# A change to a kernel

A Trainium2 kernel in raw Bass. Each change is traced through the code before it is run; then its result is given, and at the end why.

## The inputs

From the reference program:

~~~python
D_MODEL = 1024
BATCH = 1
SEQ = 512
DEPTH = 1
N_META = 16
BLOCK_Q = 128
RMS_EPS = 1e-6
MLA_HEADS = 16
MLA_Q_RANK = 256
MLA_KV_RANK = 128
MLA_NOPE_DIM = 64
MLA_ROPE_DIM = 32
MLA_V_DIM = 64
MLA_WIDTH = MLA_HEADS * MLA_V_DIM
MLA_SCALE = 1.0 / math.sqrt(MLA_NOPE_DIM + MLA_ROPE_DIM)
ROPE_THETA = 10000.0
FOX_HEADS = 16
FOX_HEAD_DIM = 64
FOX_WIDTH = FOX_HEADS * FOX_HEAD_DIM
FOX_SCALE = 1.0 / math.sqrt(FOX_HEAD_DIM)
IN_SPLITS = (MLA_Q_RANK, MLA_KV_RANK, MLA_ROPE_DIM, MLA_WIDTH,
             FOX_WIDTH, FOX_WIDTH, FOX_WIDTH, FOX_HEADS, FOX_WIDTH,
             D_MODEL, D_MODEL)
IN_WIDTH = sum(IN_SPLITS)
DEPTH_2 = 2
EPS = 1e-6
CONV_WIDTH = 3
A_HEADS = 8
A_HEAD_DIM = 64
A_WIDTH = A_HEADS * A_HEAD_DIM
POOL_WINDOWS = (2, 4, 8, 16)
B_GROUPS = len(POOL_WINDOWS)
B_GROUP_DIM = 128
B_WIDTH = B_GROUPS * B_GROUP_DIM
EVEN_IN = 3 * A_WIDTH + B_WIDTH
EVEN_MIX = A_WIDTH + B_WIDTH
CHUNK = 128
C_HEADS = 8
C_HEAD_DIM = 128
C_WIDTH = C_HEADS * C_HEAD_DIM
def setup_inputs(seed=0):
    out = dict(first_inputs(seed))
    for name, value in second_inputs(seed + 1).items():
        if name != "x":
            out[name + "_2"] = value
    return out
def setup_inputs(seed=0):
    import zlib
    import numpy as np
    out = dict(_drawn_inputs(seed))
    spreads = {}
    factors = {'sgu_norm_2': 4.754, 'b_spatial_2': 3.314, 'b_conv_ffn_2': 6.063}
    for name, (base, spread) in spreads.items():
        noise = np.random.default_rng([zlib.crc32(name.encode()), seed]).standard_normal(out[name].shape)
        drawn = base * np.exp(spread * noise) if base else spread * noise
        out[name] = __import__('jax').numpy.asarray(drawn.astype(out[name].dtype))
    for name, factor in factors.items():
        out[name] = (out[name] * factor).astype(out[name].dtype)
    return out
~~~

## The kernel

This version passes the check below. Parts that the changes do not touch are left out, as marked.

~~~python
from contextlib import ExitStack
import math
import numpy as np
import concourse.bass as bass
from concourse import mybir
F32 = mybir.dt.float32
F32R = mybir.dt.float32r
ACT = mybir.ActivationFunctionType
ALU = mybir.AluOpType
AX = mybir.AxisListType
P = 128
D = 1024
KT = D // P
SEQ = 512
META = 16
LEN = SEQ + META
NQ = SEQ // P
EPS = 1e-6
HEADS = 16
PAIRS = HEADS // 2
STEPS = 2 * PAIRS
NOPE, ROPE = 64, 32
HD = 64
# ... lines 24 to 39 left out
GROUPS = 4
DFF = 2816
FT = DFF // P
DOWN = (8, 8, 6)
C_HEADS = 8
UNIT = KT * P
VEC_ROWS = (("pre_g", 8), ("q_g", 2), ("kv_g", 1), ("post_g", 8), ("mix_g", 16), ("ffn_g", 16),
# ... lines 47 to 52 stand in the diff
        if n == name:
            return at + k
        at += rows
# ... lines 56 to 78 left out
KINDS, FIRST = plan_units()
def hybrid_blocks_kernel(nc, a, rope_t, consts, out):
    forget_dram = nc.dram_tensor("forget_rows", [2, HEADS, 2, LEN], F32, kind="Internal").ap()
    with ExitStack() as ctx:
        def sb(name, shape, dt=F32):
            return ctx.enter_context(nc.sbuf_tensor(name, shape, dt))
        sems = {}
        def sem(name):
            if name not in sems:
                sems[name] = ctx.enter_context(nc.semaphore(name))
            return sems[name]
        ps = ctx.enter_context(nc.psum_tensor("ps", [P, 8 * 512], F32))
        def bank(b, lo=0, hi=512, rows=slice(0, P)):
            return ps[rows, b * 512 + lo:b * 512 + hi]
# ... lines 93 to 99 stand in the diff
        ident_r = sb("ident_r", [P, P], F32R)
        mask_r = sb("mask_r", [P, P], F32R)
        ones = sb("ones", [P, P])
        vec = sb("vec", [P, N_VEC + 2 * FFN_ROWS])
        st = sb("stats", [P, 64])
        ident = cst[:, 0:128]
        triu = cst[:, 256:384]
        inv_count = cst[:, 384:400]
        def view(t, at, *dims):
            n = math.prod(dims)
            v = t[:, at:at + n]
            if len(dims) == 2:
                v = v.rearrange("p (a b) -> p a b", a=dims[0])
            elif len(dims) == 3:
                v = v.rearrange("p (a b c) -> p a b c", a=dims[0], b=dims[1])
# ... lines 115 to 122 stand in the diff
        p_m, at = view(ra, at, 2, SEQ)
        cq_r, at = view(ra, at, 2, 2, SEQ)
        ckv_r, at = view(ra, at, 2, LEN)
        o_r, _ = view(ra, 0, 16, 2, SEQ)
        mix_r, at = view(ra, 0, KT, 2, SEQ)
        pool_r, _ = view(ra, at, GROUPS, 2, SEQ)
        vs_r, at = view(ra, at, NQ, 2, D)
# ... lines 130 to 138 stand in the diff
        acc, at = view(tmp, at, 1, SEQ)
        sq, at = view(tmp, at, 2, SEQ)
        rest = at
        xin, _ = view(tmp, rest, 2, D)
        res_t, _ = view(tmp, rest + 2048, 2, SEQ)
        gfin, _ = view(tmp, rest + 2048, 1, D)
        sig, _ = view(tmp, rest, 4, SEQ)
        gpad, at = view(tmp, rest - 0, 2, 516)
        cnv, at = view(tmp, at, 2, SEQ)
        hid, at = view(tmp, at, 1, SEQ)
        cpad, at = view(tmp, rest, 1, 516)
        ecv, at = view(tmp, at, 1, SEQ)
        zpad, at = view(tmp, at, 2, 8 + SEQ)
        zf, at = view(tmp, at, 1, SEQ)
        wst, at = view(tmp, rest, 1, D)
        bbc, at = view(tmp, at, 1, D)
        odt, at = view(tmp, at, 2, SEQ)
# ... lines 156 to 162 left out
        HI, LO = 0, 1
        PASSES = ((HI, HI), (HI, LO), (LO, HI))
# ... lines 165 to 185 left out
        def num(c, i=0, k=0):
            return c + i * k if k else c
        def w_load(sp, c, parts, i=0, k=0):
            if c >= 2 or k:
                sp.wait_ge(sem("w_lo"), num(c, i, k) - 1)
# ... lines 191 to 210 left out
        def w_hi(act, c, i=0, k=0, kind=None):
            if c >= len(KINDS):
                return
            kind = kind or KINDS[c]
            half = k // 2
            act.wait_ge(sem(f"w_load{c % 2}"), 32 * (c // 2 + 1) + (i * (32 * half) if k else 0))
            if c >= 2:
                act.wait_ge(sem("w_used"), num(c, i, k) - 1)
            pieces = split_pairs(kind, raw[:, c % 2, :], wsp[:, c % 2, HI, :])
            for n, (src, dst) in enumerate(pieces):
                ins = act.copy(dst, src)
            ins.then_inc(sem("w_hi"), 1)
        def w_lo(dve, c, i=0, k=0, kind=None):
            if c >= len(KINDS):
                return
            kind = kind or KINDS[c]
            dve.wait_ge(sem("w_hi"), num(c, i, k) + 1)
            src = split_pairs(kind, raw[:, c % 2, :], wsp[:, c % 2, HI, :])
            dst = split_pairs(kind, raw[:, c % 2, :], wsp[:, c % 2, LO, :])
            for (r, hi), (_, lo) in zip(src, dst):
                ins = dve.tensor_tensor(lo, r, hi, ALU.subtract)
            ins.then_inc(sem("w_lo"), 1)
        def w_ready(pe, c, i=0, k=0):
            pe.wait_ge(sem("w_lo"), num(c, i, k) + 1)
        def w_tile(c, part, k, width=P):
            return wsp[:, c % 2, part, k * P:k * P + width]
        def panel(dram, col, rows=KT, row0=0):
            halves = [(rows // 2, rows), (0, rows // 2)]
            out_ = []
            for lo, hi in halves:
                src = dram[(row0 + lo) * P:(row0 + hi) * P, bass.ds(col, P)] if not isinstance(col, int) \
# ... lines 242 to 245 left out
        def product(pe, out_ap, c, moving, ks=range(KT), start=True, stop=True, n0=0):
            last = None
            total = [(k, ws, ms) for k in ks for ws, ms in PASSES]
            for n, (k, ws, ms) in enumerate(total):
                last = pe.matmul(out_ap, w_tile(c, ws, k - n0), moving(k, ms),
                                 start=start and n == 0, stop=stop and n == len(total) - 1,
                                 skip_group_check=True)
            return last
        def u_real(k, part):
            return u[:, k, part, META:LEN]
        def u_meta(k, part):
            return u[:, k, part, 0:META]
        PRO = FIRST["pro"]
        nat = big.rearrange("p a b -> p (a b)")[:, 0:5 * D].rearrange("p (t d) -> p t d", t=5)
# ... lines 260 to 271 stand in the diff
        kro = bigf[:, 6 * LEN:9 * LEN].rearrange("p (t n) -> p t n", t=3)
        fbias = st[0:HEADS, 63:64]
        def dma_prologue(sp):
# ... lines 275 to 279 left out
            rows = 0
            for name, n in VEC_ROWS:
                src = {"pre_g": a["pre_norm_g"], "q_g": a["mla_q_norm_g"], "kv_g": a["mla_kv_norm_g"],
# ... lines 283 to 303 left out
                sp.dma_start(forget_dram[s], forget_r[:, s].bitcast(F32)).then_inc(sem("forget_out"), 16)
        def act_prologue(act):
# ... lines 306 to 313 left out
            act.copy(ident_r[:], ident).then_inc(sem("cst_r"), 1)
            act.copy(mask_r[:], cst[:, 128:256]).then_inc(sem("cst_r"), 1)
# ... lines 316 to 335 left out
            act.activation(fe, fe, ACT.Ln, bias=1.0).then_inc(sem("f_act"), 1)
            for s in range(2):
# ... lines 338 to 345 stand in the diff
            act.activation(ksq[:, 0, 0:META], bank(7, 32, 48), ACT.Square).then_inc(sem("c_sq"), 1)
            w_hi(act, PRO + 4)
# ... lines 348 to 352 left out
            act.copy(ckv_r[:, HI, :], kn).then_inc(sem("c_hi"), 1)
            w_hi(act, PRO + 5)
            for t in range(2):
                act.wait_ge(sem("w_used"), PRO + 4 + t)
# ... lines 357 to 359 left out
            for t in range(2):
                act.wait_ge(sem("c_n"), 2 + t)
                act.copy(cq_r[:, t, HI, :], kn[:, 0:SEQ]).then_inc(sem("c_hi"), 1)
        def pool_prologue(pool):
            pool.memset(ones[:], 1.0).then_inc(sem("ones"), 1)
            pool.memset(v_t.bitcast(F32), 0.0)
            pool.memset(v_m.bitcast(F32), 0.0).then_inc(sem("pads"), 1)
            pool.wait_ge(sem("vec"), 1)
            pool.memset(prob_m, 0.0).then_inc(sem("pads"), 1)
        def dve_prologue(dve):
# ... lines 370 to 390 left out
            for k in range(KT):
# ... lines 392 to 395 left out
                dve.scalar_tensor_tensor(out=u[:, k, LO, 0:META], in0=bank(b + 1, 0, META),
                                         scalar=vcol("pre_g", k), in1=u[:, k, HI, 0:META],
                                         op0=ALU.mult, op1=ALU.subtract).then_inc(sem("u_lo"), 1)
            w_lo(dve, PRO + 2)
            w_lo(dve, PRO + 3)
            dve.wait_ge(sem("w_used"), PRO + 1)
# ... lines 402 to 411 left out
            dve.tensor_tensor_scan(fx, ones[0:HEADS, 0:1].to_broadcast([HEADS, LEN]), fm, 0.0, ALU.mult, ALU.add).then_inc(sem("f_dve"), 1)
# ... lines 413 to 415 left out
            for s in range(2):
                dve.wait_ge(sem("forget_hi"), s + 1)
# ... lines 418 to 424 stand in the diff
                ins = dve.tensor_tensor(kro[64:96, s, 0:META], bank(7, 16, 32, rows=rows),
                                        rope_s[64:96, s, 0:META], ALU.mult)
            ins.then_inc(sem("kpe_t"), 1)
# ... lines 428 to 435 stand in the diff
            dve.reciprocal(krs[:, 0, :], krs[:, 0, :]).then_inc(sem("c_rs"), 1)
            dve.wait_ge(sem("c_rs"), 1)
            dve.scalar_tensor_tensor(out=kn[:, META:LEN], in0=bank(2), scalar=vcol("kv_g"), in1=krs[:, 0, META:LEN],
# ... lines 439 to 442 left out
            dve.tensor_tensor(ckv_r[:, LO, :], kn, ckv_r[:, HI, :], ALU.subtract).then_inc(sem("c_lo"), 1)
# ... lines 444 to 454 left out
        def pe_prologue(pe):
# ... lines 456 to 473 left out
            for j in range(3):
# ... lines 475 to 478 left out
                product(pe, bank(j), PRO + j, u_real).then_inc(sem("w_used"), 1)
            pe.wait_ge(sem("ones"), 1)
            w_ready(pe, PRO + 3)
            product(pe, bank(3), PRO + 3, u_real).then_inc(sem("w_used"), 1)
# ... lines 483 to 486 left out
            product(pe, bank(4), PRO + 4, u_real).then_inc(sem("w_used"), 1)
# ... lines 488 to 491 left out
            ins.then_inc(sem("c_sum"), 1)
        def n_real(b):
# ... lines 494 to 503 stand in the diff
                pe.wait_ge(sem("k_split"), pr + 1)
                if fox:
                    pe.wait_ge(sem("rows"), 32 * (pr - PAIRS) + 32)
                else:
                    pe.wait_ge(sem("kpe_lo"), 1)
# ... lines 509 to 529 stand in the diff
                                   prob[:, b % 2, base + j * P:base + (j + 1) * P], ident)
            ins.then_inc(sem("transposed"), 1)
# ... lines 532 to 537 left out
        def pe_values(pe, pr, hh):
            pe.wait_ge(sem("p_split"), 8 * pr + 4 * hh + 4)
            if hh == 0:
                pe.wait_ge(sem("v_split"), pr + 1)
# ... lines 542 to 547 left out
            if hh == 1:
                pe.wait_ge(sem("pm_split"), pr + 1)
# ... lines 550 to 552 left out
                ins.then_inc(sem("values"), 1)
        def mla_q(pe, c, hh):
            for n, (k, ws, ms) in enumerate([(k, ws, ms) for k in range(2) for ws, ms in PASSES]):
                g = 2 * k + hh
                ins = pe.matmul(bank(hh), wsp[:, c % 2, ws, g * P:(g + 1) * P], cq_r[:, k, ms, :],
                                start=n == 0, stop=n == 5)
# ... lines 559 to 582 stand in the diff
                for n, (ws, ms) in enumerate(PASSES):
                    pe.matmul(bank(2), wk[ws], ckv_r[:, ms, META:LEN], start=n == 0, stop=n == 2)
# ... lines 585 to 659 stand in the diff
                act.wait_ge(sem("transposed"), 8 * pr + b - 1)
            act.activation(prob[:, b % 2, 512 - n_real(b):LEN], ps[:, s_cols(b)], ACT.Exp, bias=neg[:, b:b + 1],
                           scale=FOX_SCALE if fox else MLA_SCALE, accum_out=rs[:, b:b + 1]) \
                .then_inc(sem("exped"), 1)
        def p_views(b):
            hh, i = divmod(b, NQ)
            src = bank(B_T, 0, (i + 1) * P).rearrange("p (j n) -> p j n", n=P)
            hi, lo = (p_t[:, hh, part * NQ:part * NQ + i + 1, i * P:(i + 1) * P] for part in range(2))
            return src, hi, lo
        def act_p(act, pr, b):
            act.wait_ge(sem("transposed"), 8 * pr + b + 1)
            if not (isinstance(pr, int) and pr == 0):
                act.wait_ge(sem("values"), pr)
            src, hi, _ = p_views(b)
            act.copy(hi, src).then_inc(sem("p_hi"), 1)
        def act_z(act, s, c, kk=0, i=0):
# ... lines 676 to 745 stand in the diff
                act.copy(p_m[0:48, HI, :], bank(B_T, rows=slice(0, 48))).then_inc(sem("pm_hi"), 1)
            if gemm:
                act_v(act, s, c, gemm, kk, i)
        def dve_max(dve, pr, b, fox):
            dve.wait_ge(sem("scores"), 8 * pr + b + 1)
            dve.reduce_max(mx[:, b:b + 1], ps[:, s_cols(b)], AX.X).then_inc(sem("maxed"), 1)
# ... lines 752 to 754 left out
        def dve_norm(dve, pr, b):
            hh, i = divmod(b, NQ)
# ... lines 757 to 759 left out
            if b == 0:
                dve.wait_ge(sem("pads"), 2)
# ... lines 762 to 767 left out
        def dve_p(dve, pr, b):
            dve.wait_ge(sem("p_hi"), 8 * pr + b + 1)
            src, hi, lo = p_views(b)
            dve.tensor_tensor(lo, src, hi, ALU.subtract).then_inc(sem("p_split"), 1)
        def dve_rotate(dve, s):
            dve.wait_ge(sem("q_done"), s + 1)
            if isinstance(s, int) and s == 0:
                dve.wait_ge(sem("vec"), 1)
# ... lines 776 to 822 stand in the diff
                dve.tensor_tensor(p_m[0:48, LO, :], bank(B_T, rows=slice(0, 48)), p_m[0:48, HI, :], ALU.subtract) \
                    .then_inc(sem("pm_split"), 1)
                dve.wait_ge(sem("values"), pr + 1)
                z = big[:, idx(pr), :]
# ... lines 827 to 861 stand in the diff
                if not isinstance(s, int):
                    at_ = tuple(sp.snap(x) for x in at_)
# ... lines 864 to 869 left out
            def fox(g, c, kk, i):
# ... lines 871 to 873 left out
            c0, c8 = FIRST[("attn", 0)], FIRST[("attn", PAIRS)]
# ... lines 875 to 901 left out
                    product(pe, bank(j), c, moving).then_inc(sem("w_used"), 1)
# ... lines 903 to 910 left out
                    act.wait_ge(sem("w_used"), MIX + j + 1 + 4 * n)
# ... lines 912 to 915 left out
                act.wait_ge(sem("w_used"), MIX + 3 + 4 * n)
                w_hi(act, MIX + 4, n, 4, "full")
                act.wait_ge(sem("w_used"), MIX + 4 + 4 * n)
# ... lines 919 to 931 left out
                    dve.wait_ge(sem("w_used"), MIX + j + 3 + 4 * n)
# ... lines 933 to 959 left out
                        product(pe, bank(j), c0 + j, moving).then_inc(sem("w_used"), 1)
# ... lines 961 to 966 left out
                                .then_inc(sem("w_used"), 1)
# ... lines 968 to 994 left out
                        act.wait_ge(sem("w_used"), num(c, i, 2 * per) + 1)
# ... lines 996 to 1023 left out
                    dve.wait_ge(sem("w_used"), num(c0 + per * j + per - 1, i, 2 * per) + 1)
# ... lines 1025 to 1083 left out
                product(pe, bank(n % 4), OUT + n, u_real).then_inc(sem("w_used"), 1)
# ... lines 1085 to 1122 left out
                dve.wait_ge(sem("w_used"), OUT + n + 1)
# ... lines 1124 to 1156 left out
                    product(pe, bank(j), EV + 4 * g + j, u_real).then_inc(sem("w_used"), 1)
# ... lines 1158 to 1186 left out
                    act.wait_ge(sem("w_used"), FIRST["pool"] + 1)
# ... lines 1188 to 1205 left out
                dve.wait_ge(sem("w_used"), c + 1)
# ... lines 1207 to 1211 left out
                dve.wait_ge(sem("w_used"), c + 2)
# ... lines 1213 to 1222 left out
                dve.wait_ge(sem("w_used"), c + 3)
# ... lines 1224 to 1229 left out
                dve.wait_ge(sem("w_used"), c + 4)
# ... lines 1231 to 1273 left out
                    product(pe, bank(j), c0 + j, u_real).then_inc(sem("w_used"), 1)
# ... lines 1275 to 1284 left out
                    act.wait_ge(sem("w_used"), num(c, i, 4) + 1)
# ... lines 1286 to 1294 left out
                    act.wait_ge(sem("w_used"), num(c + 1, i, 4) + 1)
# ... lines 1296 to 1316 left out
                    dve.wait_ge(sem("w_used"), num(c, i, 4) + 1)
# ... lines 1318 to 1331 left out
                    dve.wait_ge(sem("w_used"), num(c + 1, i, 4) + 1)
# ... lines 1333 to 1372 left out
                ins.then_inc(sem("w_used"), 1)
# ... lines 1374 to 1378 left out
                product(pe, bank(n % 4), OU + n, u_real).then_inc(sem("w_used"), 1)
# ... lines 1380 to 1395 left out
                act.wait_ge(sem("w_used"), OV + n + 1)
# ... lines 1397 to 1408 left out
                act.wait_ge(sem("w_used"), OU + n + 1)
# ... lines 1410 to 1452 left out
                dve.wait_ge(sem("w_used"), OU + n + 1)
# ... lines 1454 to 1525 left out
        def dve_final(dve):
            dve_stats(dve, "down1", bc=False, tok=True)
            dve.wait_ge(sem("gf_in"), 16)
            for n in range(2 * NQ):
# ... lines 1530 to 1532 left out
                dve.tensor_tensor(o, o, gfin[:, 0, half * 512:(half + 1) * 512], ALU.mult).then_inc(sem("fin"), 1)
# ... lines 1534 to 1539 left out
        def _(sp):
# ... lines 1541 to 1552 left out
            load_residual(sp, ("down", 1), a["w_ffn_down_2"][1])
            load_final(sp)
# ... lines 1555 to 1563 stand in the diff
            pool_ffn(pool, 0, "eo")
            pool_squares(pool, "down0")
# ... lines 1566 to 1569 left out
        def _(act):
# ... lines 1571 to 1584 left out
        def _(dve):
# ... lines 1586 to 1597 left out
            dve_final(dve)
# ... lines 1599 to 1605 stand in the diff
            pe_residual(pe, "even_out", mix_tiles, before_even_out, "eo")
            pe_ffn(pe, 0, "eo")
            pe_residual(pe, ("down", 0), a_tiles, lambda e: e.wait_ge(sem("ffn_a_lo"), FT), "down0")
# ... lines 1609 to 1611 left out
            pe_residual(pe, ("down", 1), a_tiles, lambda e: e.wait_ge(sem("ffn_a_lo"), 2 * FT), "down1")
            pe_final(pe)
def rope_tables():
    half = ROPE // 2
# ... lines 1616 to 1619 left out
def constant_tables():
    i = np.arange(P)
    ident = np.eye(P, dtype=np.float32)
# ... lines 1623 to 1631 left out
def kernel(**inputs):
# ... lines 1633 to 1636 left out
    def declare(name, array):
        arrays[f"in_{name}_dram"] = array
        return nc.dram_tensor(f"in_{name}_dram", array.shape, mybir.dt.from_np(array.dtype),
# ... lines 1640 to 1648 left out
~~~

## The check

Each version is built for the chip and then run in the instruction-level simulator with its race detector on. The run must end, and the outputs must be finite and agree with the reference within bounds. A version can fail by a data race, a semaphore race, a deadlock, NaN or inf, wrong values, a read of memory that it has not written, or a refusal by the build. The simulator fills memory that was never written with NaN and refuses most reads of bytes that still belong to an earlier tile.

## Change 1, to the kernel above

~~~diff
--- before.py
+++ after.py
@@ -47,6 +47,8 @@
             ("pool_scale", 4), ("sgu_g", 8), ("conv_a", 12))
 FFN_ROWS = 4 * FT
 B_S, B_T, B_O, B_META = 4, 6, 7, 3
+V_META = 256
+ARENA = 2 * 2 * 2 * SEQ + 2 * 2 * 2 * LEN + 4 * NQ * P + 2 * P + 4 * NQ * SEQ + 2 * SEQ + 4 * SEQ + 2 * LEN
 def vec_column(name, k=0):
     at = 0
     for n, rows in VEC_ROWS:
@@ -93,7 +95,7 @@
         raw = sb("w_raw", [P, 2, UNIT])
         wsp = sb("w_split", [P, 2, 2, UNIT], F32R)
         u = sb("u", [P, KT, 2, LEN], F32R)
-        ra = sb("arena_r", [P, FT * 2 * SEQ], F32R)
+        ra = sb("arena_r", [P, ARENA], F32R)
         big = sb("big", [P, 16, SEQ])
         tmp = sb("tmp", [P, 5120])
         cst = sb("cst", [P, 400])
@@ -115,8 +117,8 @@
             elif len(dims) == 4:
                 v = v.rearrange("p (a b c d) -> p a b c d", a=dims[0], b=dims[1], c=dims[2])
             return v, at + n
-        q_t, at = view(ra, 0, 2, 2, SEQ)
-        k_t, at = view(ra, at, 2, 2, LEN)
+        q_t, at = view(ra, 0, 4, 2, SEQ)
+        k_t, at = view(ra, at, 4, 2, LEN)
         v_t, at = view(ra, at, 2, NQ, 2, P)
         v_m, at = view(ra, at, 2, P)
         p_t, at = view(ra, at, 2, 2 * NQ, SEQ)
@@ -130,9 +132,9 @@
         ws_r, _ = view(ra, at, 2, 2, D)
         a_r, _ = view(ra, 0, FT, 2, SEQ)
         prob, at = view(tmp, 0, 2, LEN)
+        v_f, _ = view(tmp, at, 1, LEN)
         rot, at = view(tmp, at, 2, SEQ)
-        rt1, at = view(tmp, at, 1, SEQ)
-        rt2, at = view(tmp, at, 1, SEQ)
+        rt, at = view(tmp, at, 2, SEQ)
         prob_m, at = view(tmp, at, NQ, P)
         rope_s, at = view(tmp, at, 2, LEN)
         rbc, at = view(tmp, 0, 1, SEQ)
@@ -260,12 +262,10 @@
         junk = big.rearrange("p a b -> p (a b)")[:, 5 * D:6 * D]
         stage = tmp[:, 0:3 * P].rearrange("p (s n) -> p s n", s=3)
         w_in = a["w_in"][0]
-        lf = big[0:16, 12, :].rearrange("p n -> p n")
         bigf = big.rearrange("p a b -> p (a b)")
         pf = [bigf[:, 6 * D + j * 528:6 * D + (j + 1) * 528] for j in range(3)]
         fx, fe, fm = (t[0:HEADS, :] for t in pf)
         forget_r = ra[0:HEADS, 0:4 * LEN].rearrange("p (s j n) -> p s j n", s=2, j=2)
-        kp1 = rt1[64:96, 0, :]
         ksq = bigf[:, 0:3 * LEN].rearrange("p (t n) -> p t n", t=3)
         krs = bigf[:, 3 * LEN:5 * LEN].rearrange("p (t n) -> p t n", t=2)
         kn = bigf[:, 5 * LEN:6 * LEN]
@@ -338,8 +338,9 @@
                 act.wait_ge(sem("f_cum"), s + 1)
                 act.copy(forget_r[:, s, HI, :], (fm, fe)[s]).then_inc(sem("forget_hi"), 1)
             act.wait_ge(sem("kpe_rot"), 1)
-            act.copy(k_t[64:96, 0, HI, :], kro[64:96, 2, :])
-            act.copy(k_t[64:96, 1, HI, :], kro[64:96, 2, :]).then_inc(sem("kpe_hi"), 1)
+            for t in range(4):
+                ins = act.copy(k_t[64:96, t, HI, :], kro[64:96, 2, :])
+            ins.then_inc(sem("kpe_hi"), 1)
             act.wait_ge(sem("w_used"), PRO + 3)
             act.wait_ge(sem("pro_meta"), 1)
             act.activation(ksq[:, 0, META:LEN], bank(2), ACT.Square)
@@ -418,7 +419,6 @@
                 dve.tensor_tensor(forget_r[:, s, LO, :], (fm, fe)[s], forget_r[:, s, HI, :], ALU.subtract) \
                     .then_inc(sem("forget_lo"), 1)
             dve.wait_ge(sem("w_used"), PRO + 2)
-            dve.wait_ge(sem("forget_out"), 32)
             for s in range(2):
                 rows = slice(32 * s, 32 * s + 32)
                 dve.tensor_tensor(kro[64:96, s, META:LEN], bank(1, rows=rows), rope_s[64:96, s, META:LEN], ALU.mult)
@@ -428,8 +428,8 @@
             dve.wait_ge(sem("kpe_t"), 1)
             dve.tensor_tensor(kro[64:96, 2, :], kro[64:96, 0, :], kro[64:96, 1, :], ALU.add).then_inc(sem("kpe_rot"), 1)
             dve.wait_ge(sem("kpe_hi"), 1)
-            for hh in range(2):
-                ins = dve.tensor_tensor(k_t[64:96, hh, LO, :], kro[64:96, 2, :], k_t[64:96, hh, HI, :], ALU.subtract)
+            for t in range(4):
+                ins = dve.tensor_tensor(k_t[64:96, t, LO, :], kro[64:96, 2, :], k_t[64:96, t, HI, :], ALU.subtract)
             ins.then_inc(sem("kpe_lo"), 1)
             w_lo(dve, PRO + 4)
             dve.wait_ge(sem("c_sd"), 1)
@@ -494,10 +494,9 @@
             return P * (b % NQ + 1)
         def s_cols(b, meta=True):
             return slice(B_S * 512 + 512 - n_real(b), B_S * 512 + 512 + (META if meta else 0))
-        def attn_units(s):
-            return FIRST[("attn", s)] if isinstance(s, int) else None
-        def pe_scores(pe, pr, b, fox):
+        def pe_scores(pe, pr, b, fox, par):
             hh, i = divmod(b, NQ)
+            slot = 2 * par + hh
             rows = slice(0, 97 if fox else 96)
             if b == 0:
                 pe.wait_ge(sem("q_split"), pr + 1)
@@ -509,21 +508,20 @@
             if not (isinstance(pr, int) and pr == 0 and b == 0):
                 pe.wait_ge(sem("exped"), 8 * pr + b)
             for n, (qs, ks) in enumerate(PASSES):
-                pe.matmul(ps[:, s_cols(b, False)], q_t[rows, hh, qs, i * P:(i + 1) * P],
-                          k_t[rows, hh, ks, META:META + n_real(b)], start=n == 0, stop=False,
+                pe.matmul(ps[:, s_cols(b, False)], q_t[rows, slot, qs, i * P:(i + 1) * P],
+                          k_t[rows, slot, ks, META:META + n_real(b)], start=n == 0, stop=False,
                           skip_group_check=True)
             pe.matmul(bank(B_S, 384, 512), ident_r[:], mask_r[:], start=False, stop=True, skip_group_check=True)
             for n, (qs, ks) in enumerate(PASSES):
-                ins = pe.matmul(bank(B_S + 1, 0, META), q_t[rows, hh, qs, i * P:(i + 1) * P],
-                                k_t[rows, hh, ks, 0:META], start=n == 0, stop=n == 2)
+                ins = pe.matmul(bank(B_S + 1, 0, META), q_t[rows, slot, qs, i * P:(i + 1) * P],
+                                k_t[rows, slot, ks, 0:META], start=n == 0, stop=n == 2)
             ins.then_inc(sem("scores"), 1)
-        def pe_transposes(pe, pr, b, prev):
+        def pe_transposes(pe, pr, b):
             pe.wait_ge(sem("normed"), 8 * pr + b + 1)
             if b:
                 pe.wait_ge(sem("p_split"), 8 * pr + b)
-            elif prev:
+            elif not (isinstance(pr, int) and pr == 0):
                 pe.wait_ge(sem("pm_split"), pr)
-                pe.wait_ge(sem("v_split"), pr + 1)
             base = 512 - n_real(b)
             for j in range(b % NQ + 1):
                 ins = pe.transpose(bank(B_T, j * P, (j + 1) * P),
@@ -559,24 +557,18 @@
             return ins
         def products_mla(pe, s, c, kk=0, i=0):
             def z(part):
-                bounds = (0, 2, 4, 5, 7, 8)
+                bounds = (0, 3, 6, 8)
                 if part == 0:
                     w_ready(pe, c, i, kk)
                     if not (isinstance(s, int) and s == 0):
                         pe.wait_ge(sem("q_split"), s)
                 ins = product(pe, bank(0), c, u_real, range(bounds[part], bounds[part + 1]),
-                              start=part == 0, stop=part == 4)
-                if part == 4:
+                              start=part == 0, stop=part == 2)
+                if part == 2:
                     ins.then_inc(sem("w_used"), 1)
-            def qa():
+            def k_and_meta():
                 w_ready(pe, c + 1, i, kk)
-                pe.wait_ge(sem("z_read"), s + 1)
-                mla_q(pe, c + 1, 0)
-            def qb():
-                mla_q(pe, c + 1, 1).then_inc(sem("q_done"), 1)
-            def k_and_meta():
                 if not (isinstance(s, int) and s == 0):
-                    pe.wait_ge(sem("k_split"), s)
                     pe.wait_ge(sem("v_split"), s)
                 wk = [wsp[:, (c + 1) % 2, part, 512:640] for part in range(2)]
                 wv = [wsp[:, (c + 1) % 2, part, 640:768] for part in range(2)]
@@ -585,75 +577,68 @@
                 for n, (ws, ms) in enumerate(PASSES):
                     pe.matmul(bank(B_META, 0, META), wk[ws], ckv_r[:, ms, 0:META], start=n == 0, stop=n == 2)
                 for n, (ws, ms) in enumerate(PASSES):
-                    ins = pe.matmul(bank(B_META, 128, 256), ckv_r[:, ms, 0:P], wv[ws], start=n == 0, stop=n == 2)
+                    ins = pe.matmul(bank(B_META, V_META, V_META + P), ckv_r[:, ms, 0:P], wv[ws],
+                                    start=n == 0, stop=n == 2)
                 ins.then_inc(sem("k_done"), 1)
-            def v():
-                if not (isinstance(s, int) and s == 0):
-                    pe.wait_ge(sem("pm_split"), s)
+            def q():
+                mla_q(pe, c + 1, 1)
+                pe.wait_ge(sem("z_read"), s + 1)
+                mla_q(pe, c + 1, 0).then_inc(sem("q_done"), 1)
+            def v(part):
+                pe.wait_ge(sem("k_split"), s + 1)
                 wv = [wsp[:, (c + 1) % 2, part, 640:768] for part in range(2)]
-                for t in range(NQ):
+                for t in (2 * part, 2 * part + 1):
                     for n, (ws, ms) in enumerate(PASSES):
-                        ins = pe.matmul(bank(B_T, t * P, (t + 1) * P), ckv_r[:, ms, META + t * P:META + (t + 1) * P],
+                        ins = pe.matmul(bank(2, t * P, (t + 1) * P), ckv_r[:, ms, META + t * P:META + (t + 1) * P],
                                         wv[ws], start=n == 0, stop=n == 2)
-                ins.then_inc(sem("w_used"), 1)
-            parts = [lambda p=p: z(p) for p in range(5)] + [qa, qb, k_and_meta]
-            return parts, v
+                if part:
+                    ins.then_inc(sem("w_used"), 1)
+            return [lambda: z(0), lambda: z(1), lambda: z(2), k_and_meta, q, lambda: v(0), lambda: v(1), None]
         def products_fox(pe, s, c, kk=0, i=0):
-            def weights_still(part, b, j):
+            def part_of(j, b, half):
                 def run():
-                    if part == 0:
+                    if half == 0:
                         w_ready(pe, c + j, i, kk)
                         if j == 0:
                             pe.wait_ge(sem("q_split"), s)
-                        elif j == 1:
+                            pe.wait_ge(sem("k_split"), s)
+                        elif j == 2:
                             pe.wait_ge(sem("z_read"), s + 1)
-                        else:
-                            pe.wait_ge(sem("k_split"), s)
                             pe.wait_ge(sem("v_split"), s)
-                    ins = product(pe, bank(b), c + j, u_real, range(4 * part, 4 * part + 4),
-                                  start=part == 0, stop=part == 1)
-                    if j == 2 and part == 1:
-                        ins = product(pe, bank(B_META, 0, META), c + j, u_meta)
-                    if part == 1:
+                    ins = product(pe, bank(b), c + j, u_real, range(4 * half, 4 * half + 4),
+                                  start=half == 0, stop=half == 1)
+                    if half and j >= 2:
+                        lo = 0 if j == 2 else P
+                        ins = product(pe, bank(B_META, lo, lo + META), c + j, u_meta)
+                    if half:
                         ins.then_inc(sem("w_used"), 1)
                 return run
-            def values(part):
-                def run():
-                    if part == 0:
-                        w_ready(pe, c + 3, i, kk)
-                    tiles = [(bank(2, t * P, (t + 1) * P), META + t * P) for t in (2 * part, 2 * part + 1)]
-                    if part:
-                        tiles.append((bank(B_META, 128, 256), 0))
-                    for dst, tok in tiles:
-                        total = [(k, us, ws) for k in range(KT) for us, ws in PASSES]
-                        for n, (k, us, ws) in enumerate(total):
-                            ins = pe.matmul(dst, u[:, k, us, tok:tok + P], w_tile(c + 3, ws, k),
-                                            start=n == 0, stop=n == len(total) - 1)
-                    if part:
-                        ins.then_inc(sem("w_used"), 1)
-                return run
-            parts = [weights_still(0, 0, 0), weights_still(1, 0, 0), weights_still(0, 0, 1), weights_still(1, 0, 1),
-                     weights_still(0, 1, 2), weights_still(1, 1, 2), values(0), values(1)]
-            return parts, None
-        def pe_step(pe, s, attn, gemm, c, kk=0, i=0):
-            parts, tail = [], None
+            return [part_of(j, b, half) for j, b in enumerate((0, 1, 0, 2)) for half in range(2)]
+        def fox_v_transposes(pe, s):
+            pe.wait_ge(sem("v_copied"), s - PAIRS + 1)
+            for t in range(NQ):
+                pe.transpose(bank(2, t * P, (t + 1) * P), v_f[:, 0, META + t * P:META + (t + 1) * P], ident)
+            pe.transpose(bank(B_META, V_META, V_META + P, rows=slice(0, META)), v_f[:, 0, 0:META], ident) \
+                .then_inc(sem("v_transposed"), 1)
+        def pe_step(pe, s, attn, gemm, par, c, kk=0, i=0):
+            parts = [None] * 8
             if gemm:
-                parts, tail = (products_mla if gemm == "mla" else products_fox)(pe, s, c, kk, i)
+                parts = (products_mla if gemm == "mla" else products_fox)(pe, s, c, kk, i)
             pr = s - 1
             for b in range(8):
                 if attn:
-                    pe_scores(pe, pr, b, attn == "fox")
-                if parts:
+                    pe_scores(pe, pr, b, attn == "fox", 1 - par)
+                if parts[b]:
                     parts[b]()
                 if attn and b:
-                    pe_transposes(pe, pr, b - 1, True)
+                    pe_transposes(pe, pr, b - 1)
             if attn:
                 pe_values(pe, pr, 0)
-                pe_transposes(pe, pr, 7, True)
+                pe_transposes(pe, pr, 7)
                 pe_transposes_meta(pe, pr)
                 pe_values(pe, pr, 1)
-            if tail:
-                tail()
+            if gemm == "fox":
+                fox_v_transposes(pe, s)
         def act_exp(act, pr, b, fox):
             act.wait_ge(sem("neg"), 8 * pr + b + 1)
             if not (isinstance(pr, int) and pr == 0 and b < 2):
@@ -676,70 +661,101 @@
             act.wait_ge(sem("w_used"), num(c, i, kk) + 1)
             act.activation(big[:, idx(s), :], bank(0) if isinstance(s, int) else bank(0).rearrange("p (a n) -> p a n", a=1),
                            ACT.Silu).then_inc(sem("z_read"), 1)
-        def qk_pieces(s, what, gemm):
-            if what == "q":
-                if gemm == "mla":
-                    return [(bank(hh, rows=slice(0, NOPE)), q_t[0:NOPE, hh], slice(0, SEQ)) for hh in range(2)] + \
-                           [(rot[64:96, hh, :], q_t[64:96, hh], slice(0, SEQ)) for hh in range(2)]
-                return [(bank(0, rows=slice(64 * hh, 64 * hh + 64)), q_t[0:HD, hh], slice(0, SEQ)) for hh in range(2)]
-            b = 2 if gemm == "mla" else 1
-            return [(bank(b, rows=slice(64 * hh, 64 * hh + 64)), k_t[0:HD, hh], slice(META, LEN)) for hh in range(2)] + \
-                   [(bank(B_META, 0, META, rows=slice(64 * hh, 64 * hh + 64)), k_t[0:HD, hh], slice(0, META))
+        def q_pieces(gemm, par):
+            slot = 2 * par
+            if gemm == "mla":
+                return [(bank(hh, rows=slice(0, NOPE)), q_t[0:NOPE, slot + hh], slice(0, SEQ)) for hh in range(2)] + \
+                       [(rot[64:96, hh, :], q_t[64:96, slot + hh], slice(0, SEQ)) for hh in range(2)]
+            return [(bank(1, rows=slice(64 * hh, 64 * hh + 64)), q_t[0:HD, slot + hh], slice(0, SEQ)) for hh in range(2)]
+        def k_pieces(gemm, par):
+            b, slot = (2 if gemm == "mla" else 0), 2 * par
+            return [(bank(b, rows=slice(64 * hh, 64 * hh + 64)), k_t[0:HD, slot + hh], slice(META, LEN))
+                    for hh in range(2)] + \
+                   [(bank(B_META, 0, META, rows=slice(64 * hh, 64 * hh + 64)), k_t[0:HD, slot + hh], slice(0, META))
                     for hh in range(2)]
-        def v_pieces(part, gemm):
-            src = bank(B_T if gemm == "mla" else 2).rearrange("p (n h d) -> p n h d", n=NQ, h=2)
+        def v_pieces(part):
+            src = bank(2).rearrange("p (n h d) -> p n h d", n=NQ, h=2)
             dst = v_t[:, part].rearrange("p n h (a d) -> p n (h a) d", a=2)[:, :, 0:4:3, :]
             out_ = [(src, dst)]
             for hh in range(2):
-                out_.append((bank(B_META, 128 + 64 * hh, 192 + 64 * hh, rows=slice(0, META)),
+                out_.append((bank(B_META, V_META + 64 * hh, V_META + 64 * hh + 64, rows=slice(0, META)),
                              v_m[32 * hh:32 * hh + META, part, 64 * hh:64 * hh + 64]))
             return out_
-        def act_qk(act, s, c, gemm, kk=0, i=0):
-            first_pair = isinstance(s, int) and s == 0
+        def old_scores_done(eng, s):
+            if not (isinstance(s, int) and s < 2):
+                eng.wait_ge(sem("scores"), 8 * s - 8)
+        def act_q(act, s, c, gemm, par, kk=0, i=0):
             if gemm == "mla":
+                act.wait_ge(sem("rotated"), s + 1)
                 act.wait_ge(sem("q_done"), s + 1)
-                act.wait_ge(sem("rotated_one"), 2 * s + 2)
             else:
                 act.wait_ge(sem("w_used"), num(c + 1, i, kk) + 1)
-            if not first_pair:
-                act.wait_ge(sem("scores"), 8 * s)
-            for src, dst, cols in qk_pieces(s, "q", gemm):
+            if isinstance(s, int) and s == 0:
+                act.wait_ge(sem("forget_out"), 32)
+            old_scores_done(act, s)
+            for src, dst, cols in q_pieces(gemm, par):
                 ins = act.copy(dst[:, HI, cols], src)
             ins.then_inc(sem("q_hi"), 1)
+        def act_k(act, s, c, gemm, par, kk=0, i=0):
             if gemm == "mla":
                 act.wait_ge(sem("k_done"), s + 1)
             else:
-                act.wait_ge(sem("w_used"), num(c + 3, i, kk) + 1)
-            for src, dst, cols in qk_pieces(s, "k", gemm):
+                act.wait_ge(sem("w_used"), num(c + 2, i, kk) + 1)
+            old_scores_done(act, s)
+            for src, dst, cols in k_pieces(gemm, par):
                 ins = act.copy(dst[:, HI, cols], src)
             ins.then_inc(sem("k_hi"), 1)
+        def act_v_copy(act, s, c, kk=0, i=0):
+            act.wait_ge(sem("w_used"), num(c + 3, i, kk) + 1)
+            if isinstance(s, int) and s == PAIRS:
+                act.wait_ge(sem("q_split"), PAIRS)
+            else:
+                act.wait_ge(sem("v_transposed"), s - PAIRS)
+            act.copy(v_f[:, 0, META:LEN], bank(2))
+            act.copy(v_f[:, 0, 0:META], bank(B_META, P, P + META)).then_inc(sem("v_copied"), 1)
         def act_v(act, s, c, gemm, kk=0, i=0):
             if isinstance(s, int) and s == 0:
                 act.wait_ge(sem("pads"), 1)
             else:
                 act.wait_ge(sem("values"), s)
-            act.wait_ge(sem("w_used"), num(c + (1 if gemm == "mla" else 3), i, kk) + 1)
+            if gemm == "mla":
+                act.wait_ge(sem("w_used"), num(c + 1, i, kk) + 1)
+            else:
+                act.wait_ge(sem("v_transposed"), s - PAIRS + 1)
             act.wait_ge(sem("k_split"), s + 1)
-            for src, dst in v_pieces(HI, gemm):
+            for src, dst in v_pieces(HI):
                 ins = act.copy(dst, src)
             ins.then_inc(sem("v_hi"), 1)
-        def act_step(act, s, attn, gemm, c, kk=0, i=0, nxt=None):
+        def act_step(act, s, attn, gemm, par, c, kk=0, i=0, nxt=None):
             pr = s - 1
             for b in range(8):
-                if gemm == "fox" and b in (0, 2, 4):
-                    w_hi(act, c + 1 + b // 2, i, kk, "full")
-                if gemm == "mla" and b == 0:
-                    w_hi(act, c + 1, i, kk, "qkv")
                 if attn:
                     act_exp(act, pr, b, attn == "fox")
-                if gemm and b == (1 if gemm == "fox" else 4):
-                    act_z(act, s, c, kk, i)
-                if gemm and b == 6:
-                    w_hi(act, nxt, i, kk, "full")
+                if gemm == "mla":
+                    if b == 0:
+                        w_hi(act, c + 1, i, kk, "qkv")
+                    elif b == 3:
+                        act_z(act, s, c, kk, i)
+                        w_hi(act, nxt, i, kk, "full")
+                    elif b == 4:
+                        act_k(act, s, c, gemm, par, kk, i)
+                elif gemm == "fox":
+                    if b in (0, 2, 4):
+                        w_hi(act, c + 1 + b // 2, i, kk, "full")
+                    if b == 2:
+                        act_z(act, s, c, kk, i)
+                    elif b == 5:
+                        act_q(act, s, c, gemm, par, kk, i)
+                    elif b == 6:
+                        w_hi(act, nxt, i, kk, "full")
+                    elif b == 7:
+                        act_k(act, s, c, gemm, par, kk, i)
                 if attn and b:
                     act_p(act, pr, b - 1)
-            if gemm:
-                act_qk(act, s, c, gemm, kk, i)
+                if gemm == "mla" and b == 6:
+                    act_q(act, s, c, gemm, par, kk, i)
+            if gemm == "fox":
+                act_v_copy(act, s, c, kk, i)
             if attn:
                 act_p(act, pr, 7)
                 act.wait_ge(sem("pm_transposed"), pr + 1)
@@ -776,47 +792,62 @@
             else:
                 dve.wait_ge(sem("q_split"), s)
             for hh in range(2):
-                n = 2 * s + hh
-                if hh or not (isinstance(s, int) and s == 0):
-                    dve.wait_ge(sem("rotated_one"), n)
-                dve.tensor_tensor(rt1[64:96, 0, :], bank(hh, rows=slice(64, 96)), rope_s[64:96, 0, META:LEN], ALU.mult)
-                dve.tensor_tensor(rt2[64:96, 0, :], bank(hh, rows=slice(96, 128)), rope_s[64:96, 1, META:LEN],
-                                  ALU.mult).then_inc(sem("rotating"), 1)
-                dve.wait_ge(sem("rotating"), n + 1)
-                dve.tensor_tensor(rot[64:96, hh, :], rt1[64:96, 0, :], rt2[64:96, 0, :], ALU.add) \
-                    .then_inc(sem("rotated_one"), 1)
-        def dve_qk(dve, s, gemm):
+                dve.tensor_tensor(rot[64:96, hh, :], bank(hh, rows=slice(64, 96)), rope_s[64:96, 0, META:LEN],
+                                  ALU.mult)
+                ins = dve.tensor_tensor(rt[64:96, hh, :], bank(hh, rows=slice(96, 128)), rope_s[64:96, 1, META:LEN],
+                                        ALU.mult)
+            ins.then_inc(sem("rotating"), 1)
+        def pool_rotate(pool, s):
+            if isinstance(s, int) and s == 0:
+                pool.wait_ge(sem("pads"), 2)
+            else:
+                pool.wait_ge(sem("rotated"), s)
+            pool.wait_ge(sem("rotating"), s + 1)
+            pool.tensor_tensor(rot[64:96, :, :], rot[64:96, :, :], rt[64:96, :, :], ALU.add) \
+                .then_inc(sem("rotated"), 1)
+        def dve_q(dve, s, gemm, par):
             dve.wait_ge(sem("q_hi"), s + 1)
-            for src, dst, cols in qk_pieces(s, "q", gemm):
+            for src, dst, cols in q_pieces(gemm, par):
                 ins = dve.tensor_tensor(dst[:, LO, cols], src, dst[:, HI, cols], ALU.subtract)
             ins.then_inc(sem("q_split"), 1)
+        def dve_k(dve, s, gemm, par):
             dve.wait_ge(sem("k_hi"), s + 1)
-            for src, dst, cols in qk_pieces(s, "k", gemm):
+            for src, dst, cols in k_pieces(gemm, par):
                 ins = dve.tensor_tensor(dst[:, LO, cols], src, dst[:, HI, cols], ALU.subtract)
             ins.then_inc(sem("k_split"), 1)
-        def dve_v(dve, s, gemm):
+        def dve_v(dve, s):
             dve.wait_ge(sem("v_hi"), s + 1)
-            for (src, dst), (_, hi) in zip(v_pieces(LO, gemm), v_pieces(HI, gemm)):
+            for (src, dst), (_, hi) in zip(v_pieces(LO), v_pieces(HI)):
                 ins = dve.tensor_tensor(dst, src, hi, ALU.subtract)
             ins.then_inc(sem("v_split"), 1)
-        def dve_step(dve, s, attn, gemm, c, kk=0, i=0, nxt=None):
+        def dve_step(dve, s, attn, gemm, par, c, kk=0, i=0, nxt=None):
             pr = s - 1
             for b in range(8):
                 if attn:
                     dve_max(dve, pr, b, attn == "fox")
                     dve_norm(dve, pr, b)
-                if gemm == "fox" and b in (0, 2, 4):
-                    w_lo(dve, c + 1 + b // 2, i, kk, "full")
-                if gemm == "mla" and b == 0:
-                    w_lo(dve, c + 1, i, kk, "qkv")
-                if gemm and b == 6:
-                    w_lo(dve, nxt, i, kk, "full")
+                if gemm == "mla":
+                    if b == 0:
+                        w_lo(dve, c + 1, i, kk, "qkv")
+                    elif b == 3:
+                        w_lo(dve, nxt, i, kk, "full")
+                    elif b == 4:
+                        dve_k(dve, s, gemm, par)
+                    elif b == 5:
+                        dve_rotate(dve, s)
+                elif gemm == "fox":
+                    if b in (0, 2, 4):
+                        w_lo(dve, c + 1 + b // 2, i, kk, "full")
+                    elif b == 5:
+                        dve_q(dve, s, gemm, par)
+                    elif b == 6:
+                        w_lo(dve, nxt, i, kk, "full")
                 if attn and b:
                     dve_p(dve, pr, b - 1)
-            if gemm == "mla":
-                dve_rotate(dve, s)
-            if gemm:
-                dve_qk(dve, s, gemm)
+                if b == 7 and gemm == "mla":
+                    dve_q(dve, s, gemm, par)
+                elif b == 7 and gemm:
+                    dve_k(dve, s, gemm, par)
             if attn:
                 dve_p(dve, pr, 7)
                 dve.wait_ge(sem("pm_hi"), pr + 1)
@@ -827,35 +858,49 @@
                 o = bank(B_O) if isinstance(pr, int) else bank(B_O).rearrange("p (a n) -> p a n", a=1)
                 dve.tensor_tensor(z, o, z, ALU.mult).then_inc(sem("gated"), 1)
             if gemm:
-                dve_v(dve, s, gemm)
-        def pool_rows(pool, g):
-            pool.wait_ge(sem("scores"), 8 * (g + PAIRS))
-            if isinstance(g, int) and g == 0:
-                pool.memset(q_t[64:96].bitcast(F32), 0.0).then_inc(sem("aug"), 1)
-                pool.memset(k_t[64:96].bitcast(F32), 0.0).then_inc(sem("aug"), 1)
-                pool.memset(k_t[96:97, :, HI, :].bitcast(F32), 1.0)
-                pool.memset(k_t[96:97, :, LO, :].bitcast(F32), 0.0).then_inc(sem("aug"), 1)
-                pool.wait_ge(sem("aug"), 3)
-                pool.memset(q_t[64:65, :, HI, :].bitcast(F32), 1.0).then_inc(sem("aug"), 1)
-                pool.wait_ge(sem("aug"), 4)
+                dve_v(dve, s)
+        def pool_rows(pool, g, par):
+            pool.wait_ge(sem("scores"), 8 * (g + PAIRS - 1))
+            slots = slice(2 * par, 2 * par + 2)
+            if isinstance(g, int):
+                pool.wait_ge(sem("rotated"), PAIRS)
+                for n, (dst, value) in enumerate(((q_t[64:96, slots], 0.0), (k_t[64:96, slots], 0.0),
+                                                  (k_t[96:97, slots, HI, :], 1.0), (k_t[96:97, slots, LO, :], 0.0),
+                                                  (q_t[64:65, slots, HI, :], 1.0))):
+                    pool.memset(dst.bitcast(F32), value).then_inc(sem("aug"), 1)
+                    pool.wait_ge(sem("aug"), 5 * g + n + 1)
                 pool.wait_ge(sem("forget_out"), 32)
             h0 = 2 * g
             cum = forget_dram[0, bass.ds(h0, 2)]
-            pool.dma_start(q_t[96:97].bitcast(F32), cum[:, :, META:LEN].rearrange("(a h) j n -> a h j n", a=1)) \
+            pool.dma_start(q_t[96:97, slots].bitcast(F32), cum[:, :, META:LEN].rearrange("(a h) j n -> a h j n", a=1)) \
                 .then_inc(sem("rows"), 16)
-            pool.dma_start(k_t[64:65].bitcast(F32), forget_dram[1, bass.ds(h0, 2)].rearrange("(a h) j n -> a h j n", a=1)) \
+            pool.dma_start(k_t[64:65, slots].bitcast(F32),
+                           forget_dram[1, bass.ds(h0, 2)].rearrange("(a h) j n -> a h j n", a=1)) \
                 .then_inc(sem("rows"), 16)
+        def pool_attention(pool):
+            pool_rotate(pool, 0)
+            with pool.Fori(1, PAIRS) as s:
+                pool_rotate(pool, s)
+            pool_rows(pool, 0, 0)
+            pool_rows(pool, 1, 1)
+            with pool.Fori(1, PAIRS // 2) as g:
+                pool_rows(pool, 2 * g, 0)
+                pool_rows(pool, 2 * g + 1, 1)
         def steps(eng, step):
-            c0 = FIRST[("attn", 0)]
-            step(0, None, "mla", c0, 0, 0, c0 + 2)
-            step(1, "mla", "mla", c0 + 2, 0, 0, c0 + 4)
-            with eng.Fori(2, PAIRS) as i:
-                step(i, "mla", "mla", c0, 2, i, c0 + 2)
-            c8 = FIRST[("attn", PAIRS)]
-            step(PAIRS, "mla", "fox", c8, 0, 0, c8 + 4)
-            with eng.Fori(1, PAIRS) as i:
-                step(i + PAIRS, "fox", "fox", c8, 4, i, c8 + 4)
-            step(STEPS, "fox", None, None)
+            c0, c8 = FIRST[("attn", 0)], FIRST[("attn", PAIRS)]
+            step(0, None, "mla", 0, c0, 0, 0, c0 + 2)
+            step(1, "mla", "mla", 1, c0 + 2, 0, 0, c0 + 4)
+            with eng.Fori(1, PAIRS // 2) as i:
+                for par in range(2):
+                    c = c0 + 2 * par
+                    step(2 * i + par, "mla", "mla", par, c, 4, i, c + 2)
+            step(PAIRS, "mla", "fox", 0, c8, 0, 0, c8 + 4)
+            step(PAIRS + 1, "fox", "fox", 1, c8 + 4, 0, 0, c8 + 8)
+            with eng.Fori(1, PAIRS // 2) as i:
+                for par in range(2):
+                    c = c8 + 4 * par
+                    step(2 * i + (PAIRS + par), "fox", "fox", par, c, 8, i, c + 4)
+            step(STEPS, "fox", None, 0, None)
         def load_attention(sp):
             def mla(s, c, kk, i):
                 at_ = (s * P, s * 192, s * 256)
@@ -1555,9 +1600,7 @@
         @block.gpsimd
         def _(pool):
             pool_prologue(pool)
-            pool_rows(pool, 0)
-            with pool.Fori(1, PAIRS) as g:
-                pool_rows(pool, g)
+            pool_attention(pool)
             pool_squares(pool, "out")
             pool_squares(pool, "e")
             pool_squares(pool, "eo")
@@ -1599,7 +1642,7 @@
         @block.tensor
         def _(pe):
             pe_prologue(pe)
-            steps(pe, lambda *x: pe_step(pe, *x[:6]))
+            steps(pe, lambda *x: pe_step(pe, *x[:7]))
             pe_mix(pe)
             pe_out(pe)
             pe_even(pe)
~~~

### Trace

1. The hunks in order.
- Constants: `V_META = 256` and `ARENA`.
- `ra` resized from `FT * 2 * SEQ` to `ARENA`.
- `q_t` and `k_t` grow from 2 to 4 slots, which moves `v_t`, `v_m`, `p_t`, `p_m`, `cq_r` and `ckv_r`.
- In `tmp`, `v_f` enters after `prob`, and `rt` of 2 by `SEQ` replaces `rt1` and `rt2`.
- `lf` and `kp1` are removed.
- Prologue: the rope rows of k are copied to four slots (`kpe_hi`, `kpe_lo`), and the DVE wait on `forget_out` goes.
- PE: `pe_scores` takes a slot. `pe_transposes` loses its `v_split` wait. MLA products have new parts. Fox v is computed channel-major, copied to `v_f`, and transposed into bank 2 and bank 3 at column 256 (`v_copied`, `v_transposed`).
- ACT and DVE: q, k and v are split into separate helpers with new positions in the step.
- Pool: `pool_rotate` (`rotated`) is added, and `pool_rows` is done per parity.
- `steps` is unrolled by two, with factors 4 and 8 for units.

2. Arena size. The views take q_t 4·2·512 = 4096, k_t 4·2·528 = 4224 (8320), v_t 2048 (10368), v_m 256 (10624), p_t 2·8·512 = 8192 (18816), p_m 1024 (19840), cq_r 2048 (21888) and ckv_r 1056 (22944). `ARENA` sums 4096 + 4224 + 2048 + 256 + 8192 + 1024 + 2048 + 1056 = 22944, so the views end exactly at its edge. `a_r` needs 22·1024 = 22528, which also fits.

3. SBUF total in bytes per partition. w_raw 8192, w_split 16384, u 33792, arena 91776, big 32768, tmp 20480, cst 1600, ident_r, mask_r and ones 1536, stats 256. `VEC_ROWS` sums to 75, so vec is (75 + 176)·4 = 1004. The total is 207788. The Trainium skill's SBUF page gives about 208 KiB usable, which leaves about 5,000 beside the printed tensors. Space is not the problem.

4. Does the same care hold inside `tmp`? Its allocation is the unchanged context line `tmp = sb("tmp", [P, 5120])`. The chain of views from 0:
- `prob`, 2·528 = 1056, ends at 1056.
- `v_f`, 1·528, ends at 1584.
- `rot`, 2·512, ends at 2608.
- `rt`, 2·512, ends at 3632.
- `prob_m`, 4·128, ends at 4144.
- `rope_s`, 2·528 = 1056, ends at 5200.

The end, 5200, exceeds 5120 by 80 floats. Before the change the chain was 1056, 2080, 2592, 3104, 3616, 4672, which fits. `v_f` adds 528 and `rt` adds nothing net over `rt1` plus `rt2`.

5. Could another reading of `view` absorb the 80? It takes `v = t[:, at:at + n]` with `n = math.prod(dims)`, so the slice is `tmp[:, 4144:5200]` on a 5120-wide row. If the slice is checked, it is refused at that line, before any instruction exists. If it is clipped as a Python slice is, 976 columns remain. `rearrange("p (a b) -> p a b", a=2)` then yields rows of 488, and `rope_s[64:96, s, META:LEN]` has 472 columns against the 512 of `bank(1, rows=rows)` and `kro[64:96, s, META:LEN]`. The elementwise operand shapes then disagree in the prologue. If neither is checked, the second table row runs 320 bytes past `tmp` into whatever is allocated next, most likely `cst`, which is the next `sb` call. The Trainium skill's SBUF page describes an access pattern that runs past its tensor's row as continuing along the same partition.

6. Do the other `tmp` chains show that 5120 is really the edge? With `rbc` at 0:512, `acc` at 512:1024 and `sq` at 1024:2048, `rest` is 2048. `res_t` ends at 4096 + 1024 = 5120 and `odt` ends at 2048 + 1024 + 1024 + 1024 = 5120. The tensor was sized exactly by those later phases, so no slack exists for `rope_s`.

7. The removed `forget_out` wait. `forget_r` occupies arena columns 0 to 2111 on partitions 0–15, which overlap `q_t` slots 0 and 1 and part of slot 2. The k rope copies start at column 4096, outside it. The first q write is in `act_q`, where s = 0 waits `sem("forget_out"), 32`. DVE's low parts follow through `q_hi`. This hazard closes at that wait.

8. Slot reuse of q and k. At s = 2, `act_k` writes slots 0 and 1, last read by the scores of pair 0. `old_scores_done` waits for 8·2 − 8 = 8, which is all eight scores of pair 0. At s = 15 it waits for 112, which covers pair 13. `pool_rows(pool, 0, 0)` waits for 8·7 = 56, so pair 6 is finished with slots 0 and 1. `pool_rows(pool, 1, 1)` waits for 64, covering pair 7. Both agree with the parity.

9. Rotation. For s = 0, DVE increments `rotating` to 1, Pool waits for 1 and increments `rotated` to 1, and ACT waits for that. For s = 7 the value is 8, which is `PAIRS`, as `pool_rows` expects. Both Pool inputs and its output lie in SBUF on partitions 64–95, legal for an engine without PSUM access. DVE overwrites `rot` for s only after `q_split` s, which follows the earlier reads.

10. Fox v. `act_v_copy` fills `v_f` and increments `v_copied` to s − 7. PE waits for `s - PAIRS + 1`, the same number, and its last transpose increments `v_transposed`. The next copy waits for `v_transposed` s − 8, so bytes still being read are not overwritten. The meta transpose writes 16 rows of bank 3 at columns 256–383, which `v_pieces` reads. The aug waits run 1 to 5 for g = 0 and 6 to 10 for g = 1, in order.

11. Unit indices. MLA at i = 1, par 0 gives c0 + 4, and par 1 gives c0 + 6. At i = 3, par 1 the value is c0 + 14, the last MLA pair. Fox at i = 1 gives c8 + 8, and at i = 3, par 1 gives c8 + 28. These follow the two- and four-unit cadence.

12. Weighing. The printed handshakes traced above are consistent, while `rope_s` ends 80 floats beyond `tmp` on every schedule. It is met while the program is traced, either at the slice itself or at the first operand whose length no longer matches. The forecast is a refusal at build. An out-of-bounds report is the second possibility, if the range is checked only at run time.

Verdict before the run: the build refuses it (chance of passing: 3 in 100).

### Result

The version failed with a data race.

~~~text
PsumBankConflict: PSUM bank conflict (core 0): Activation READ(ps) and the earlier PE WRITE(ps) both use PSUM bank 3, partitions 0-31, and nothing orders them: the earlier instruction is PE instruction #1645 and engine Activation is only synchronized with PE instructions through #1621.
Prior Instruction I-7421 :  PE Matmult out=[dt.float32@ps_set+1664:[[4096, 128], [1, 16]]] in=[dt.float32r@u_set+3168:[[8448, 128], [1, 16]], dt.float32r@w_split_set+1408:[[4096, 128], [1, 128]]] start_tensor_calc=False stop_tensor_calc=False tile_size=(128, 128) tile_position=(0, 0) 
Current Instruction I-1738 : ACT TensorCopy out=[dt.float32r@arena_r_set+4096:[[22944, 64], [1, 16]]] in=[dt.float32@ps_set+1536:[[4096, 64], [1, 16]]] 
~~~

## Trying a fix

The message sets ACT's copy of bank 3 columns 0–15 into k_t slot 0, from `act_k` at step 8, against PE #1645 at column 128. Its operands, `u` k = 3 HI and weight k = 3 LO, make it the 12th matmul of the j = 3 meta product. After #1621, the last matmul of score 7, come 12 real matmuls, then 12 meta: 1645. `act_k` waits only for unit c + 2, while the change writes v's meta columns beside k's. A PE wait on `k_split` in that part would deadlock: `dve_k` follows `dve_p(6)`, whose transposes follow the part. So `act_k` must wait for unit c + 3. The same slip: `act_v_copy` reads bank 3 unordered with `dve_k`'s reads. It needs `k_split`, as `act_v` has.

~~~diff
--- before.py
+++ after.py
@@ -701,5 +701,5 @@
                 act.wait_ge(sem("k_done"), s + 1)
             else:
-                act.wait_ge(sem("w_used"), num(c + 2, i, kk) + 1)
+                act.wait_ge(sem("w_used"), num(c + 3, i, kk) + 1)
             old_scores_done(act, s)
             for src, dst, cols in k_pieces(gemm, par):
@@ -712,4 +712,5 @@
             else:
                 act.wait_ge(sem("v_transposed"), s - PAIRS)
+            act.wait_ge(sem("k_split"), s + 1)
             act.copy(v_f[:, 0, META:LEN], bank(2))
             act.copy(v_f[:, 0, 0:META], bank(B_META, P, P + META)).then_inc(sem("v_copied"), 1)
~~~

Both k readers now start after PE's last product into bank 3, and the copy to `v_f` starts after `dve_k`. PE part 7 needs neither event, and `dve_k` needs only `k_hi` and transposes already reachable, so no cycle appears. Space is unchanged: `v_f` discards its end offset and shares `rot`, guarded by `q_split`. The later PE transposes into bank 3 follow `p_split` from after `dve_k`. The remaining risk is a fault in later fox steps that this one hid. Chance of passing: 82 in 100.

The patched version failed with a semaphore race.

~~~text
SemaphoreRace: PE (I-7496) waits for semaphore $128 rows >= 32, which can be met by Pool (I-970) (incremented it to 16), Pool (I-971) (incremented it to 32) and also by Pool (I-985) (incremented it to 48), Pool (I-986) (incremented it to 64): on hardware the wait may pass after either.
~~~

### A second try, on top of the first

The run reports no bank conflict and stops at a later PE instruction, so the first repair held and a second fault of the change now shows. The wait is in `pe_scores` for pair 8: `rows` at 32. Pool I-970 and I-971 are the two counted DMAs of `pool_rows(pool, 0, 0)`; I-985 and I-986, the uncounted ones of `pool_rows(pool, 1, 1)`. The change lowered the guard to `8 * (g + PAIRS - 1)`. For g = 1 that is 64, reached by pair 7, before PE's wait ahead of pair 8's scores. So the later increments follow neither the wait nor the counted ones. Going back to the old guard, `8 * (g + PAIRS)`, would give up loading ahead. Pool should wait for `rows` at 32·g before issuing the next two DMAs, for every g above 0, in the loop too.

~~~diff
--- before.py
+++ after.py
@@ -873,4 +873,6 @@
                 pool.wait_ge(sem("forget_out"), 32)
             h0 = 2 * g
+            if not (isinstance(g, int) and g == 0):
+                pool.wait_ge(sem("rows"), 32 * g)
             cum = forget_dram[0, bass.ds(h0, 2)]
             pool.dma_start(q_t[96:97, slots].bitcast(F32), cum[:, :, META:LEN].rearrange("(a h) j n -> a h j n", a=1)) \
~~~

Each pair of row DMAs is now issued after both earlier pairs' counted increments have landed, so PE's wait for 32·(g + 1) can be met only by those it counts. Pool waits on DMAs that it has already issued, so no cycle arises. The compute semaphores `v_copied`, `v_transposed`, `rotated` and `aug` each rise on one engine in order. Slots and space do not change. What remains is a fault in the later fox steps or the register-valued waits of the unrolled loop. Chance of passing: 83 in 100.

The patched version passed the check.

The pass confirms both repairs together, though not on a chip. No run tested the `k_split` wait in `act_v_copy` alone. Its need is read from the code: without it nothing orders that read of bank 3 against `dve_k`'s. The patch cures both reported faults. It gives up `act_k` overlapping v's product, and a pair's row DMAs being in flight with the previous pair's. The last forecast says "both earlier pairs' counted increments"; g = 1 has one earlier pair, g = 0 none.

## Why change 1 failed

PSUM accesses by two engines need order per bank and quadrant, even at disjoint columns: the Trainium skill's PSUM page says an overlap raises `PSUM_COLLISION` and spoils reads, so a chip could show this fault too. `act_qk` waited for unit c + 3 before reading k.

Uncounted increments that could meet the wait in place of the counted ones must follow the wait or the counted ones. The old guard, `8 * (g + PAIRS)`, put them after PE's wait.

The trace in hindsight. Step 4 misread `v_f, _ = view(tmp, at, 1, LEN)`. The end offset is discarded, so `v_f` shares columns with `rot` and does not push the later views along. `rot` starts at 1056 and ends at 2080, `rt` ends at 3104, `prob_m` at 3616 and `rope_s` at 4672, which fits in 5120. Steps 5, 6 and 12 rest on the wrong end, 5200, and so does the forecast of a refusal.

Step 10 followed `v_f` and the transposes but never set `act_k` beside v's second half in PE's parts. The loop `enumerate((0, 1, 0, 2))`, the line `lo = 0 if j == 2 else P` and the `act_k` wait `num(c + 2, i, kk) + 1` showed two engines in one bank.

Step 8 checked slot reuse but not the shared `rows` semaphore. The DMAs of g = 0 and g = 1 can be in flight together, so mixed increments can meet `32 * (pr - PAIRS) + 32`. The first try's run reported that hazard. Step 12 vouches only for the handshakes traced above, and neither faulty wait was among them. The patched version passes with its added wait on `rows`.

To carry over. When a change moves a PSUM read earlier or lets two products share a bank, list every engine's accesses to that bank by bank and quadrant, not by column. For each pair, find the wait that covers the last matmul of the neighbouring product. When it lowers a guard before a DMA, recount which increments can meet each wait. In a chain of views, check whether each one passes its end offset on.
